# A change to a kernel

A Trainium2 kernel in raw Bass. Each change is traced through the code before it is run; then its result is given, and at the end why.

## The inputs

From the reference program:

~~~python
D_MODEL = 1024
BATCH = 1
SEQ = 512
DEPTH = 1
D_MIX = D_MODEL
DA_HEADS = 4
DA_HEAD_DIM = 64
DA_VAL_DIM = 2 * DA_HEAD_DIM
DA_QK = DA_HEADS * 2 * DA_HEAD_DIM
DA_WIDTH = DA_HEADS * DA_VAL_DIM
ML_HEADS = 4
ML_HEAD_DIM = (D_MIX - DA_WIDTH) // ML_HEADS
ML_WIDTH = ML_HEADS * ML_HEAD_DIM
ML_CONV = 4
ML_CHUNK = 64
IN_SPLITS = (DA_QK, DA_QK, DA_WIDTH, ML_WIDTH, ML_WIDTH, ML_WIDTH, ML_WIDTH, ML_HEADS, ML_HEADS)
N_IN = sum(IN_SPLITS)
MEM_LEN = 256
X_HEADS = 4
X_HEAD_DIM = D_MODEL // X_HEADS
N_GROUPS = 4
EXPERTS_PER_GROUP = 8
N_EXPERTS = N_GROUPS * EXPERTS_PER_GROUP
TOP_K = 2
D_EXPERT = 512
MOE_BLOCK = 128
Q_BLOCK = 128
ROPE_THETA = 10000.0
EPS = 1e-6
DEPTH_2 = 2
N_A = DEPTH_2 // 2
N_B = DEPTH_2 - N_A
CONV_CH = D_MODEL
CONV_W = 3
HEAD_DIM = 64
N_HEADS = D_MODEL // HEAD_DIM
N_KV_HEADS = 4
GROUP = N_HEADS // N_KV_HEADS
WINDOW = 128
BLOCK = 128
ROT_DIM = HEAD_DIM // 4
ROPE_THETA_2 = 500000.0
NEG_INF = -1e30
_drawn_inputs = setup_inputs
def setup_inputs(seed=0):
    out = dict(first_inputs(seed))
    for name, value in second_inputs(seed + 1).items():
        if name != "x":
            out[name + "_2"] = value
    return out
def setup_inputs(seed=0):
    import zlib
    import numpy as np
    out = dict(_drawn_inputs(seed))
    spreads = {}
    factors = {'ml_conv_b': 2.809,
     'ml_norm_g': 2.915,
     'norm_x_g': 4.585,
     'norm_mem_g': 5.724,
     'b_router_group': 3.744,
     'b_router_expert': 4.88,
     'ln_a_2': 2.677,
     'ln_kv_2': 8.0,
     'k_norm_2': 8.0,
     'ln_b_2': 8.0,
     'q_norm_2': 8.0,
     'sinks_2': 64.0}
    for name, (base, spread) in spreads.items():
        noise = np.random.default_rng([zlib.crc32(name.encode()), seed]).standard_normal(out[name].shape)
        drawn = base * np.exp(spread * noise) if base else spread * noise
        out[name] = jnp.asarray(drawn.astype(out[name].dtype))
    for name, factor in factors.items():
        out[name] = (out[name] * factor).astype(out[name].dtype)
    return out
~~~

## The kernel

This version passes the check below. Parts that the changes do not touch are left out, as marked.

~~~python
import math
from contextlib import ExitStack
import numpy as np
import concourse.bass as bass
from concourse import mybir
F32 = mybir.dt.float32
F32R = mybir.dt.float32r
BF16 = mybir.dt.bfloat16
I32 = mybir.dt.int32
U32 = mybir.dt.uint32
ALU = mybir.AluOpType
ACT = mybir.ActivationFunctionType
AX = mybir.AxisListType
P = 128
D = 1024
SEQ = 512
NT = SEQ // P
KD = D // P
MEM = 256
# ... lines 20 to 42 left out
CONST_COLS = [("ident", P), ("mask_qk", P), ("mask_kq", P), ("rot", P), ("before", P), ("ones", P),
# ... lines 44 to 51 left out
def shape_constants():
# ... lines 53 to 57 left out
    put("ident", np.eye(P))
# ... lines 59 to 156 left out
def second_plan():
# ... lines 158 to 166 left out
    def uses(engine, whats, opens=True, closes=True):
        for what in whats:
            if opens:
                opened.append(what)
                by[what] = engine
            if closes:
                closed.append(what)
    turned = lambda t: [("x5_t", t, b) for b in range(2)]
    uses("dve", [("wa", 0, t) for t in range(NT)], closes=False)
    for t in range(NT):
        uses("dve", [("wa", 1, t)], closes=False)
        closed += [("wa", 0, t), ("wa", 1, t)]
        if t >= 1:
            uses("dve", turned(t - 1))
    uses("act", [("kv", t) for t in range(NT - 1)], closes=False)
    uses("dve", turned(NT - 1))
    uses("act", [("kv", NT - 1)], closes=False)
    closed += [("kv", t) for t in range(NT)]
    uses("act", [("q", n, t) for n in range(2) for t in range(NT)])
# ... lines 186 to 195 stand in the diff
        if i >= 4:
            uses("dve", [("wv", i - 4)])
        if i in OUT_AT:
            uses("dve", [("wb",) + OUT_AT[i]])
    uses("dve", [("wb", n, NT - 1) for n in range(2)])
# ... lines 201 to 208 left out
        self.filled = filled
        self.after = after
        self.emptied = of_engine
def number(opened, closed, by, base, act0, dve0):
# ... lines 213 to 217 left out
    filled = {what: base + n + 1 for n, what in enumerate(closed)}
    uses = {}
    for n, what in enumerate(opened):
        if what[0] == "skip":
            continue
        last = opened[n - 8] if n >= 8 else None
        if last and last[0] == "skip":
            last = opened[n - 16]
        after = (by[last], emptied[last]) if last else None
        uses[what] = Use(n, what, by[what], filled[what], after, emptied[what])
    return uses, count["act"], count["dve"]
# ... lines 229 to 234 left out
def build(nc, a, out):
# ... lines 236 to 238 left out
    V, _, _ = number(*second_plan(), n1, act1, dve1)
    ctx = ExitStack()
    with ctx:
# ... lines 242 to 244 left out
        def sem(name):
            if name not in sems:
                sems[name] = ctx.enter_context(nc.semaphore(name))
            return sems[name]
# ... lines 249 to 255 left out
        X = sb("X", NT * D)
        XN = region("XN", NT * D)
        HT = region("HT", KD * SEQ)
# ... lines 259 to 262 left out
        B2 = sb("B2", NT * SEQ)
# ... lines 264 to 276 left out
        ident = const("ident")
# ... lines 278 to 291 left out
        ss, ms, root, rstd = col(80), col(80), col(80), col(80)
# ... lines 293 to 297 left out
        def f3(t, shape, at=0):
            n = int(np.prod(shape))
            v = t[:, at:at + n]
            if len(shape) == 2:
                return v.rearrange("p (a b) -> p a b", a=shape[0])
            return v.rearrange("p (a b c) -> p a b c", a=shape[0], b=shape[1])
        x_rows, xn, hT = f3(X, (NT, D)), f3(XN, (NT, D)), f3(HT, (KD, SEQ))
# ... lines 305 to 312 left out
        moT = f3(B2, (HEADS, SEQ))
# ... lines 314 to 324 left out
        sdT = f3(HT, (2, NT, SEQ))
        mem_rows = f3(A1, (MT, D))
        memT, mem_lo = f3(A0, (KD, MEM)), f3(A0, (KD, MEM), KD * MEM)
        lowT = f3(ring[4], (KD, SEQ))
        y2_lo = f3(A0, (KD, SEQ))
        xqT, xkT, xv_rows = f3(A0, (KD, SEQ)), f3(B2, (KD, MEM)), f3(B0, (MT, D))
        xe = f3(E, (4, MEM))
        xn2, spare2 = f3(A0, (NT, D)), f3(B1, (2, D))
        pT = f3(B1, (2, MT, SEQ))
        w_slot = [[ring[1], ring[3], A1], [ring[0], ring[2], ring[4]], [XN, HT, A0]]
# ... lines 335 to 341 left out
        tab_w = B2[:, 2 * ITEMS:3 * ITEMS]
        router_w = f3(B2, (KD, GROUPS + EXPERTS), 256)
        sel1h = f3(B2, (2, NT, EXPERTS), 600)
        selb = f3(B2, (NT, EXPERTS), 860)
        rw = B2[:, 1000:2048]
# ... lines 347 to 353 left out
        bank_filled = sem("bank_filled")
        emptied = {"act": sem("emptied_by_act"), "dve": sem("emptied_by_dve")}
        def wait_emptied(eng, use):
            eng.wait_ge(emptied[use.by], use.emptied)
# ... lines 358 to 361 left out
        def w_cols(w, c0, n=512):
            return w.rearrange("(p k) n -> p k n", k=KD)[:, :, c0:c0 + n]
        def w_nat(w, c0, n=512):
            return w.rearrange("(k p) n -> p k n", p=P)[:, :, c0:c0 + n]
# ... lines 366 to 370 left out
        sel8 = f3(B2, (2 * NT, EXPERTS), 600)
# ... lines 372 to 383 left out
        y_back = [f3(XN if t < 2 else A0, (2, D), 2048 * (t % 2)) for t in range(NT)]
        g_fin, g_a_row = B0[:, 0:D], B0[:, D:2 * D]
        x3g = [y_back[t][:, 1, :] for t in range(NT)]
        cbuf, zbuf = f3(B2, (4, SEQ)), f3(B0, (4, SEQ))
        vbuf = f3(B1, (4, SEQ + CONV2 - 1))
        cacc = f3(E, (4, SEQ))
        xn5, spare5 = f3(E, (2, D)), f3(B2, (2, D))
        k_rows, v_rows2 = f3(B0, (NT * WKV, WD)), f3(B0, (NT, WKV * WD), NT * WKV * WD)
        q_rows = f3(XN, (NT, D))
        sq_buf = f3(E, (4, SEQ))
        k_dup, k2T = f3(B2, (NT, 2 * WKV * WD)), f3(B1, (WKV, SEQ))
        q2T, zT = f3(A0, (KD, SEQ)), f3(A1, (KD, SEQ))
        wS = f3(HT, (4, 4, 2 * P))
        wpT = f3(E, (2, 2, 4 * P))
        yT2 = f3(XN, (KD, SEQ))
        w_in = a["w_in"][0]
        w_a, w_b = a["w_in_a_2"][0], a["w_in_b_2"][0]
        chunk_list, chunk_no = [], {}
        chunk_gain = {"kv": g_kv, "q0": g_b, "q1": g_b, "zz0": g_b, "zz1": g_b}
        split_by_dve = ("c0", "u0", "kv", "q0", "q1", "zz0", "zz1", "wb0", "wb1")
        def add_chunk(name, src, us, last, by_half=True):
            chunk_no[name] = len(chunk_list)
            chunk_list.append((src, us[last].filled, by_half))
        add_chunk("dq", w_cols(w_in, 0), U, ("qk", 3), False)
        add_chunk("dk", w_cols(w_in, 512), U, ("qk", 7), False)
        add_chunk("dv", w_cols(w_in, 1024), U, ("dv", 3), False)
        for n, name in enumerate(("mq", "mk", "mv", "mo")):
            add_chunk(name, w_cols(w_in, 1536 + 512 * n), U, ("proj", 4 * n + 3), False)
        for n in range(2):
            add_chunk(f"wo{n}", w_nat(a["w_out"][0], 512 * n), U, ("wo", n, 3))
        for n in range(2):
            add_chunk(f"xk{n}", w_cols(a["w_xk"][0], 512 * n), U, ("xk", 4 * n + 3))
        for n in range(2):
            add_chunk(f"xv{n}", w_cols(a["w_xv"][0], 512 * n), U, ("xv", n, MT - 1))
        for n in range(2):
            add_chunk(f"xq{n}", w_cols(a["w_xq"][0], 512 * n), U, ("xq", 4 * n + 3))
        for n in range(2):
            add_chunk(f"xw{n}", w_nat(a["w_xo"][0], 512 * n), U, ("xw", n, 3), n == 0)
        first_chunks = len(chunk_list)
        for n in range(2):
            for f, name in ((1, "c"), (2, "u"), (3, "z"), (0, "b")):
                add_chunk(f"{name}{n}", w_cols(w_a, D * f + 512 * n), V, (name, 4 * n + 3), name != "c" or n > 0)
        for n in range(2):
            add_chunk(f"wa{n}", w_nat(a["w_out_a_2"][0], 512 * n), V, ("wa", n, 3), n == 0)
        add_chunk("kv", w_cols(a["w_kv_2"], 0), V, ("kv", 3))
# ... lines 429 to 435 stand in the diff
        by_dve = [c for name, c in chunk_no.items() if name in split_by_dve]
        w_loaded = [sem(f"w_loaded{q}") for q in range(4)]
        w_high_ready, w_split, w_split_dve = sem("w_high_ready"), sem("w_split"), sem("w_split_dve")
        first_half_read = sem("first_half_read")
        def quarter(g, high):
# ... lines 441 to 473 left out
        def _(sp):
# ... lines 475 to 482 left out
            for c in range(first_chunks):
# ... lines 484 to 487 left out
                if c == 0:
                    sp.dma_start(w_gates, w_cols(w_in, 3584, 8)).then_inc(sem("w_gates_loaded"), 16)
# ... lines 490 to 530 left out
            for n, c in enumerate(("c0", "u0")):
# ... lines 532 to 563 left out
        def _(pool):
# ... lines 565 to 595 left out
            def low_parts(c0, c1):
                for c in range(c0, c1):
# ... lines 598 to 675 left out
                        .then_inc(sem("ov_stored"), 16)
                    pool.wait_ge(sem("ov_stored"), 16 * k)
            pool.nop().then_inc(sem("rows_stored"), 1)
            low_parts(first_chunks, len(chunk_list))
            for j in range(16):
                n = 2 * P if j // WKV else P
                c = 8 * (j % 2)
                pool.wait_ge(sem("w_recip_ready"), j + 1)
                S = wS[:, j % 4, :, 0:n]
                pool.tensor_tensor(S, S, rz[:, c + 4:c + 8].unsqueeze(2).to_broadcast([P, 4, n]), ALU.mult)\
                    .then_inc(sem("wp_ready"), 1)
        @block.tensor
        def _(pe):
            done = [0]
            def fill(us, *what):
                u = us[what]
                assert u.opened == done[0], what
                done[0] += 1
                if u.after:
                    pe.wait_ge(emptied[u.after[0]], u.after[1])
                return bank[u.bank]
            def spin(o, n):
                for _ in range(n):
                    pe.matmul(o[:, 0:2 * P], ident, cst[:, 0:2 * P], start=True, stop=True)
# ... lines 700 to 708 left out
            def split_gemm(o, lhs, rhs):
                for k in range(KD):
                    last = passes(o, lhs, rhs, k, k == 0, k == KD - 1)
                return last.then_inc(bank_filled, 1)
            def weights(c):
                def part(k, c0=0, c1=512):
                    g = 2 * c + k // 4
                    return quarter(g, True)[:, k % 4, c0:c1], quarter(g, False)[:, k % 4, c0:c1]
                return part
            def chunk(name):
                c = chunk_no[name]
                wait_split(pe, c, 1)
                return weights(c)
            def gemm_by_half(name, us, fills, n, lhs, rhs, second_half=None):
                c = chunk_no[name]
                part = weights(c)
                outs = [fill(us, *f)[:, 0:n] for f in fills]
# ... lines 726 to 739 left out
            def to_cols(name, us, fills, hi, lo, n=SEQ):
                gemm_by_half(name, us, fills, n, lambda m, part, k: part(k, P * m, P * m + P),
                             lambda m, part, k: (hi[:, k, :], lo[:, k, :]))
            def cols(k, c0=0, c1=SEQ):
                return hT[:, k, c0:c1], lowT[:, k, c0:c1]
            def turn(us, name, src, ready):
                for k in range(KD):
                    o = fill(us, name, k)
                    for t in range(NT):
                        if k == 0:
                            pe.wait_ge(ready, t + 1)
                        last = pe.transpose(o[:, P * t:P * t + P], src[:, t, k:D:KD], ident)
# ... lines 752 to 755 left out
            outs = [fill(U, "qk", j)[:, :] for j in range(HEADS)]
# ... lines 757 to 764 left out
            split_gemm(fill(U, "gate")[0:GATE_M, :], lambda k: (w_gates_split[0][:, k, :], w_gates_split[1][:, k, :]), cols)
            def rotate(j):
                o = fill(U, "qk_rot", j)
                wait_emptied(pe, U["qk", j])
                pe.matmul(o[:, :], const("rot"), qkT[:, j, :], start=True, stop=True).then_inc(bank_filled, 1)
            w = chunk("dk")
            for m in range(HEADS):
                rotate(m)
                split_gemm(fill(U, "qk", HEADS + m)[:, :], lambda k: w(k, P * m, P * m + P), cols)
            w = chunk("dv")
            for t in range(NT):
                rotate(HEADS + t)
                split_gemm(fill(U, "dv", t)[:, :], lambda k: cols(k, P * t, P * t + P), w)
            for i in range(16 + 3):
                if i < 16:
                    h, qb = divmod(i, NT)
                    n = P * (qb + 1)
                    for m in range(2):
                        o = fill(U, "ds", i, m)
# ... lines 784 to 787 left out
                    w = chunk(("mq", "mk", "mv", "mo")[i // 4])
                    m = i % 4
                    o = fill(U, "proj", i)
                    if 8 <= i < 12:
                        split_gemm(o[:, :], lambda k: cols(k, P * m, P * m + P), w)
                    else:
                        split_gemm(o[:, :], lambda k: w(k, P * m, P * m + P), cols)
                if 2 <= i < 18:
                    j = i - 2
                    o = fill(U, "da_t", j)
                    pe.wait_ge(sem("da_ready"), j + 1)
                    for kb in range(j % NT + 1):
                        last = pe.transpose(o[:, P * kb:P * kb + P], e_buf[:, j % 2, 0, P * kb:P * kb + P], ident)
                    last.then_inc(bank_filled, 1)
                if i >= 3:
                    j = i - 3
                    h, qb = divmod(j, NT)
                    o = fill(U, "do", j)
# ... lines 806 to 808 left out
            o = fill(U, "gates_t")
            pe.wait_ge(sem("gates_ready"), 1)
            for v, src in enumerate((g_bb, g_ex)):
                for t in range(NT):
                    last = pe.transpose(o[:, 16 * v + 4 * t:16 * v + 4 * t + 4], src[:, P * t:P * t + P],
                                        ident[0:HEADS, 0:HEADS])
# ... lines 815 to 819 left out
            def turn_y(m):
                o = fill(U, "y_t", m)
                pe.wait_ge(sem("y_rows_ready"), m + 1)
                for t in range(NT):
                    src = o_rows[:, t, m, :] if m < 4 else hm_rows[:, t, m - 4, :]
                    last = pe.transpose(o[:, P * t:P * t + P], src, ident)
                last.then_inc(bank_filled, 1)
            for h in range(HEADS + 1):
                if h < HEADS:
                    pe.matmul(fill(U, "m_row", h)[:, :], pick[:, P * h:P * h + P], g_M, start=True, stop=True)\
                      .then_inc(bank_filled, 1)
                    for kb in range(NT):
                        o = fill(U, "ms", h, kb)
# ... lines 833 to 837 left out
                if h >= 1:
                    for qb in range(NT):
                        o = fill(U, "mh", h - 1, qb)
# ... lines 841 to 846 left out
            def out_half(outs, n, t, h):
                part = weights(chunk_no[f"wo{n}"])
                for k in range(4 * h, 4 * h + 4):
                    last = passes(outs[t], lambda k: (yT[:, k, P * t:P * t + P], lowT[:, k, P * t:P * t + P]), part, k,
                                  k == 0, k == KD - 1)
                return last
            outs = [[fill(U, "wo", 0, t)[:, :] for t in range(NT)]]
# ... lines 854 to 862 left out
            outs.append([fill(U, "wo", 1, t)[:, :] for t in range(NT)])
# ... lines 864 to 892 left out
            for i in range(16 + 4):
# ... lines 894 to 905 left out
                if cross_out(i):
                    h, d = cross_out(i)
                    c0 = MEM * h + P * d
# ... lines 909 to 949 left out
            o = fill(U, "table")
# ... lines 951 to 956 left out
            def turn_rows(q, b):
                for k in range(4):
                    last = pe.transpose(bank[b][:, P * k:P * k + P], xg[q][:, k:512:4], ident)
# ... lines 960 to 971 left out
            def turn_gated(b):
                for k in range(4):
                    last = pe.transpose(bank[4 + b][:, SLOTS * k:SLOTS * k + SLOTS], gg[b][0:SLOTS, k:512:4],
                                        ident[0:SLOTS, 0:SLOTS])
# ... lines 976 to 1038 left out
            def turn_x4(t):
                for b in range(2):
                    o = fill(V, "x4_t", t, b)
# ... lines 1042 to 1045 left out
                    for k in range(4):
                        last = pe.transpose(o[:, P * k:P * k + P], y_back[t][:, 0, 4 * b + k:D:KD], ident)
# ... lines 1048 to 1050 left out
            outs = [fill(V, "c", j) for j in range(4)]
            part = chunk("c0")
            spin(outs[0], 4)
            for h in range(2):
                wait_emptied(pe, V["x4_t", 2 * h + 1, 1])
                at = slice(2 * P * h, 2 * P * h + 2 * P)
                for j, o in enumerate(outs):
                    for k in range(KD):
                        last = passes(o[:, at], lambda k: part(k, P * j, P * j + P),
                                      lambda k: (hT[:, k, at], lowT[:, k, at]), k, k == 0, k == KD - 1)
# ... lines 1061 to 1064 left out
            for n in range(2):
                for name in ("cuzb" if n else "uzb"):
                    to_cols(f"{name}{n}", V, [(name, 4 * n + m) for m in range(4)], hT, lowT)
# ... lines 1068 to 1072 left out
            def turn_tile(t):
                pe.wait_ge(sem("x5n_ready"), t + 1)
                for b in range(2):
                    o = fill(V, "x5_t", t, b)
                    for k in range(4):
                        last = pe.transpose(o[:, P * k:P * k + P], xn5[:, t % 2, 4 * b + k:D:KD], ident)
                    last.then_inc(bank_filled, 1)
            wa = [weights(chunk_no[f"wa{n}"]) for n in range(2)]
            outs = [fill(V, "wa", 0, t)[:, :] for t in range(NT)]
# ... lines 1082 to 1088 left out
            for t in range(NT):
                half_rows(outs[t], wa[0], yT, y2_lo, t, 1).then_inc(bank_filled, 1)
                o = fill(V, "wa", 1, t)[:, :]
# ... lines 1092 to 1099 left out
            for t in range(NT):
                if t == NT - 1:
                    turn_tile(t)
                outs.append(fill(V, "kv", t)[:, :])
                wait_emptied(pe, V["x5_t", t, 1])
                last = half_rows(outs[t], kv, hT, lowT, t, 0)
            last.then_inc(first_half_read, 1)
            wait_split(pe, chunk_no["kv"], 1)
            for t in range(NT):
                half_rows(outs[t], kv, hT, lowT, t, 1).then_inc(bank_filled, 1)
            for n in range(2):
                to_rows(f"q{n}", V, [("q", n, t) for t in range(NT)], hT, lowT)
            to_cols("zz0", V, [("zz", m) for m in range(4)], hT, lowT)
            pe.wait_ge(sem("k2_ready"), 1)
            for g in range(WKV):
                o = fill(V, "k_t", g)
                for t in range(NT):
                    last = pe.transpose(o[:, P * t:P * t + P], k_dup[:, t, P * g:P * g + P], ident)
                last.then_inc(bank_filled, 1)
            pe.wait_ge(sem("q2_ready"), 1)
            for p in range(8):
                o = fill(V, "q_t", p)
# ... lines 1122 to 1128 stand in the diff
            def out_block(n, t):
                o = fill(V, "wb", n, t)[:, :]
                w = chunk(f"wb{n}")
                pe.wait_ge(sem("y3_low_ready"), 4 * t + 4)
                split_gemm(o, lambda k: (yT2[:, k, P * t:P * t + P], lowT[:, k, P * t:P * t + P]), w)
            for i in range(16 + 4):
                if i < 16:
                    nb, g = divmod(i, WKV)
                    k0, n = (P * (nb - 1), 2 * P) if nb else (0, P)
                    outs = [fill(V, "ws", i, hh) for hh in range(2)]
                    mask = band16[:, 2 * P - n:].unsqueeze(1).to_broadcast([P, 2, n])
                    for hh in range(2):
                        pe.matmul(outs[hh][:, 0:2 * n].rearrange("p (r k) -> p r k", r=2), ident16, mask,
                                  start=True, stop=False, skip_group_check=True)
                    for pr in range(2):
                        for hh in range(2):
                            r = slice(64 * hh, 64 * hh + 64)
                            last = pe.matmul(outs[hh][:, n * pr:n * pr + n], q2T[r, 2 * g + pr, P * nb:P * nb + P],
# ... lines 1147 to 1152 stand in the diff
                    pe.wait_ge(sem("wp_ready"), j + 1)
                    for kt in window_tiles(j):
                        o = fill(V, "wp", j, kt)
                        for q in range(4):
                            c0 = P * (kt - (nb == 0))
                            last = pe.transpose(o[:, P * q:P * q + P], wS[:, j % 4, q, c0:c0 + P], ident)
                        last.then_inc(bank_filled, 1)
                if i >= 4:
                    j = i - 4
                    nb, g = divmod(j, WKV)
                    o = fill(V, "wv", j)
                    kts = window_tiles(j)
                    for kt in kts:
                        wait_emptied(pe, V["wp", j, kt])
# ... lines 1167 to 1178 left out
        def _(act):
            done = emptied["act"]
            def filled(u):
                act.wait_ge(bank_filled, u.filled)
                return bank[u.bank]
            summed = [0]
            def sums(src, t, c, out_=None):
                n = summed[0]
                summed[0] += 1
                if out_ is None:
                    act.wait_ge(sem("ss_ready"), n - 1)
                    out_ = E[:, D * (n % 2):D * (n % 2) + D]
# ... lines 1191 to 1194 left out
            def roots(c0, c1):
                rooted[0] += 1
                act.wait_ge(sem("ms_ready"), rooted[0])
                act.activation(root[:, c0:c1], ms[:, c0:c1], ACT.Sqrt).then_inc(sem("root_ready"), 1)
# ... lines 1199 to 1202 left out
            def high_half(name, h):
# ... lines 1204 to 1208 left out
                if name in chunk_gain:
                    gain = chunk_gain[name]
                    for k in range(4):
                        last = act.activation(r32(hi[:, k, :]), raw[:, k, :], ACT.Copy,
                                              scale=gain[:, 4 * h + k:4 * h + k + 1])
                else:
                    last = act.activation(r32(hi), raw, ACT.Copy)
                last.then_inc(w_high_ready, 1)
            def high_cols(us, name, gain):
                for k in range(KD):
                    o = filled(us[name, k])
                    act.activation(r32(hT[:, k, :]), o[:, :], ACT.Copy, scale=gain[:, k:k + 1])\
                       .then_inc(sem("high_ready"), 1)
            act.wait_ge(sem("one_ready"), 1)
            act.activation(root[:, 79:80], ms[:, 79:80], ACT.Sqrt)
# ... lines 1224 to 1228 left out
            for k in range(KD):
                o = filled(U["x_t", k])
                act.activation(r32(hT[:, k, :]), o[:, :], ACT.Copy, scale=g_mix[:, k:k + 1])\
# ... lines 1232 to 1234 left out
                act.activation(r32(hi), lo, ACT.Copy).then_inc(sem("dq_high_ready"), 1)
            high_parts("dk")
            for j in range(HEADS):
                o = filled(U["qk", j])
                act.activation(qkT[:, j, :], o[:, :], ACT.Copy).then_inc(done, 1)
            act.wait_ge(sem("gate_abs_ready"), 1)
            act.activation(g_ex, g_l, ACT.Exp).then_inc(act_step, 1)
# ... lines 1242 to 1244 left out
            act.activation(lam_s[:, 2:4], lam_s[:, 0:2], ACT.Exp).then_inc(sem("lam_exp_ready"), 1)
            high_parts("dv")
            for j in range(HEADS, 2 * HEADS):
                o = filled(U["qk", j])
                act.activation(qkT[:, j, :], o[:, :], ACT.Copy).then_inc(done, 1)
            high_parts("mq")
            for t in range(NT):
                o = filled(U["dv", t])
                act.activation(dv_rows[:, t, :], o[:, :], ACT.Copy).then_inc(done, 1)
            act.wait_ge(sem("qk_rotated"), 2 * HEADS)
            for i in range(16 + 3):
                if i < 16 and i % 4 == 0:
                    high_parts(("mk", "mv", "mo", "wo0")[i // 4])
                if i < 16:
# ... lines 1259 to 1263 left out
                    for m in range(2):
                        c = 2 * (i % 2) + m
                        o = filled(U["ds", i, m])
                        act.activation(e_buf[:, i % 2, m, 0:n], o[:, 0:n], ACT.Exp, bias=neg[:, c:c + 1],
                                       scale=DA_DIM ** -0.5, accum_out=zsum[:, c:c + 1]).then_inc(done, 1)
                    if i < 8:
                        o = filled(U["proj", i])
                        act.activation(mqkT[:, i, :], o[:, :], ACT.Copy).then_inc(done, 1)
                    elif i >= 12:
                        o = filled(U["proj", i])
                        act.activation(moT[:, i - 12, :], o[:, :], ACT.Copy).then_inc(done, 1)
                if i >= 3:
# ... lines 1276 to 1278 left out
                    act.activation(o_rows[:, qb, h, :], o[:, 0:P], ACT.Copy).then_inc(act_step, 1)
                    act.wait_ge(act_step, 2 + j)
                    act.activation(o[:, 0:P], o[:, 0:P], ACT.Square, accum_out=ss[:, 32 + j:33 + j]).then_inc(done, 1)
                if i == 13:
                    act.wait_ge(sem("conv_done"), 8)
                    for m in range(8):
                        act.activation(mqkT[:, m, :], mqkT[:, m, :], ACT.Silu).then_inc(sem("silu_ready"), 1)
            def high_y(m):
                o = filled(U["y_t", m])
                act.activation(r32(yT[:, m, :]), o[:, :], ACT.Copy, scale=g_sub_s).then_inc(sem("high_ready"), 1)
            wait_emptied(act, U["gates_t",])
            act.activation(em, mT, ACT.Exp, scale=-1.0).then_inc(sem("em_ready"), 1)
            for h in range(HEADS):
                o = filled(U["m_row", h])
                act.wait_ge(sem("diag_ready"), h + 1)
                for kb in range(NT):
# ... lines 1295 to 1298 left out
                    if kb < NT - 1:
                        rest = act.activation(d_buf[:, n % 2, P:SEQ - P * kb], o[:, P * kb + P:SEQ], ACT.Exp, bias=bias)
                        if kb == NT - 2:
                            rest.then_inc(done, 1)
                    act.activation(d_buf[:, n % 2, 0:P], arg_diag[:, h % 2, P * kb:P * kb + P], ACT.Exp,
# ... lines 1304 to 1322 left out
            for m in range(4, 8):
                wait_emptied(act, U["y_t", m])
                act.activation(r32(yT[:, m, :]), lowT[:, m, :], ACT.Copy).then_inc(sem("high_ready"), 1)
# ... lines 1326 to 1328 left out
            for k in range(KD // 2):
                o = filled(U["mem_t", k])
                for kk in range(2):
                    last = act.activation(r32(memT[:, 2 * k + kk, :]), o[:, MEM * kk:MEM * kk + MEM], ACT.Copy,
# ... lines 1333 to 1339 left out
            for m in range(8):
# ... lines 1341 to 1343 left out
                act.activation(xkT[:, m, :], o[:, 0:MEM], ACT.Copy).then_inc(done, 1)
            high_cols(U, "x1_t", g_x)
            high_parts("xv1")
            for n in range(2):
                if n == 1:
                    high_parts("xq0")
                for t in range(MT):
                    o = filled(U["xv", n, t])
                    act.activation(xv_rows[:, t, 512 * n:512 * n + 512], o[:, :], ACT.Copy).then_inc(done, 1)
            high_parts("xq1")
            for m in range(8):
                if m == 4:
                    high_parts("xw0")
                    act.activation(root[:, 79:80], ms[:, 79:80], ACT.Exp)
                o = filled(U["xq", m])
                act.activation(xqT[:, m, :], o[:, :], ACT.Copy, scale=1.0 / 16).then_inc(done, 1)
            for i in range(16 + 4):
                if i in (4, 8):
                    high_half("xw1", i // 8)
                if i < 16:
# ... lines 1364 to 1368 left out
                    act.activation(xe[:, i % 4, :], o[:, 0:MEM], ACT.Exp, bias=neg[:, c:c + 1],
                                   accum_out=zsum[:, c:c + 1]).then_inc(done, 1)
                if cross_out(i):
                    h, d = cross_out(i)
                    o = filled(U["xo", h, d])
                    act.activation(r32(yT[:, 2 * h + d, :]), o[:, :], ACT.Copy).then_inc(sem("high_ready"), 1)
            for t in range(NT + 1):
# ... lines 1376 to 1378 left out
                if t >= 1:
                    o = filled(U["x2_t", t - 1, 0])
                    act.activation(hT[:, 0:4, P * t - P:P * t], o[:, :].rearrange("p (k q) -> p k q", k=4), ACT.Copy)\
# ... lines 1382 to 1385 left out
            act.activation(pexp[:, :, 0:GROUPS + 1], dif[:, :, 0:GROUPS + 1], ACT.Exp).then_inc(sem("pexp_ready"), 1)
            h_done, g_turned = sem("h_done"), sem("g_turned")
            def silu(b):
                return act.activation(sil[b][SLOTS:P, :], bank[2 + b][0:SLOTS, :], ACT.Silu)
            def gated_cols(b):
                return act.activation(gT[b], bank[4 + b][:, 0:4 * SLOTS].rearrange("p (k s) -> p k s", k=4), ACT.Copy)
# ... lines 1392 to 1415 left out
            high_parts("c0", "u0")
            act.activation(root[:, 79:80], ms[:, 79:80], ACT.Sqrt)
# ... lines 1418 to 1423 left out
            def high_x4(t):
                for b in range(2):
                    o = filled(V["x4_t", t, b])
                    act.activation(r32(hT[:, 4 * b:4 * b + 4, P * t:P * t + P]),
                                   o[:, :].rearrange("p (k q) -> p k q", k=4), ACT.Copy).then_inc(sem("high_ready"), 1)
# ... lines 1429 to 1443 left out
            for t in range(NT):
                act.wait_ge(sem("x4n_ready"), t + 1)
                act.activation(x_rows[:, t, :], x3g[t], ACT.Copy, scale=rstd[:, 16 + 2 * t:17 + 2 * t])\
                   .then_inc(sem("x4_ready"), 1)
            for n in range(2):
                js = range(4 * n, 4 * n + 4)
                for j in js:
# ... lines 1451 to 1453 left out
                    act.activation(cbuf[:, j % 4, :], o[:, :], ACT.Copy).then_inc(done, 1)
                high_parts(f"z{n}", f"b{n}")
                for j in js:
# ... lines 1457 to 1459 left out
                    act.activation(zbuf[:, j % 4, :], o[:, :], ACT.Silu).then_inc(done, 1)
                high_parts(("c1", "wa0")[n])
                for j in js:
                    wait_emptied(act, V["b", j])
                    act.activation(r32(yT[:, j, :]), y2_lo[:, j, :], ACT.Copy).then_inc(sem("high_ready"), 1)
                high_parts(("u1", "wa1")[n])
            def high_tile(t):
                for b in range(2):
                    o = filled(V["x5_t", t, b])
                    act.activation(r32(hT[:, 4 * b:4 * b + 4, P * t:P * t + P]),
                                   o[:, :].rearrange("p (k q) -> p k q", k=4), ACT.Copy).then_inc(sem("high_ready"), 1)
# ... lines 1471 to 1481 left out
            for t in range(NT):
                o = filled(V["kv", t])
                act.activation(k_rows[:, WKV * t:WKV * t + WKV, :], o[:, 0:256].rearrange("p (g d) -> p g d", g=WKV),
                               ACT.Copy)
                act.activation(v_rows2[:, t, :], o[:, 256:512], ACT.Copy)
                act.activation(sq_buf[:, t, 0:256], o[:, 0:256], ACT.Square).then_inc(done, 1)
            roots(0, 16)
            for n in range(2):
                high_parts(("q1", "zz0")[n])
                for t in range(NT):
                    o = filled(V["q", n, t])
                    act.wait_ge(sem("sq_used"), NT * n + t + 1)
                    act.activation(q_rows[:, t, 512 * n:512 * n + 512], o[:, :], ACT.Copy)
# ... lines 1495 to 1497 left out
            high_parts("zz1")
            for m in range(4):
                o = filled(V["zz", m])
                act.activation(zT[:, m, :], o[:, :], ACT.Silu).then_inc(done, 1)
            high_half("wb0", 0)
# ... lines 1503 to 1512 stand in the diff
                v = lambda t: t[:, 2 * g:2 * g + 2, P * nb:P * nb + P]
                act.activation(r32(v(yT2)), v(lowT), ACT.Copy).then_inc(sem("high_ready"), 1)
            def high_piece(p):
                g = 2 * chunk_no["wb1"] + p // 4
                if p % 4 == 0:
                    act.wait_ge(w_loaded[g % 4], 16 * (g // 4 + 1))
                    wait_half_read(act, g - 4)
                act.activation(r32(quarter(g, True)[:, p % 4, :]), quarter(g, False)[:, p % 4, :], ACT.Copy)\
                   .then_inc(sem("wb1_high_ready"), 1)
# ... lines 1522 to 1527 stand in the diff
                    for hh in range(2):
                        o = filled(V["ws", i, hh])
                        for pr in range(2):
                            q = 2 * hh + pr
                            c = 8 * (i % 2) + q
                            last = act.activation(wS[:, i % 4, q, 0:n], o[:, n * pr:n * pr + n], ACT.Exp,
                                                  bias=neg[:, c:c + 1], scale=WD ** -0.5, accum_out=zsum[:, c:c + 1])
# ... lines 1535 to 1540 stand in the diff
                    o = filled(V["wp", j, 0])
# ... lines 1542 to 1549 stand in the diff
            def filled(u):
                dve.wait_ge(bank_filled, u.filled)
                return bank[u.bank]
            def own(ins):
                then_own(dve, ins, dve_step, dve_n)
            ss_total, ms_total = [0], [0]
            def rstds(n_sums, spans):
# ... lines 1557 to 1560 left out
                for c0, c1, width in spans:
                    last = dve.tensor_scalar(ms[:, c0:c1], ss[:, c0:c1], 1.0 / width, EPS, ALU.mult, ALU.add)
                last.then_inc(sem("ms_ready"), 1)
                dve.wait_ge(sem("root_ready"), ms_total[0])
                own(dve.reciprocal(rstd[:, spans[0][0]:spans[-1][1]], root[:, spans[0][0]:spans[-1][1]]))
            def normalise(c0, ready):
                for t in range(NT):
                    dve.tensor_scalar(xn[:, t, :], x_rows[:, t, :], rstd[:, c0 + t:c0 + t + 1], None, ALU.mult)\
# ... lines 1569 to 1573 left out
            def low_cols(us, name, gain):
                for k in range(KD):
                    o = filled(us[name, k])
                    wait_high()
                    dve.scalar_tensor_tensor(r32(lowT[:, k, :]), o[:, :], gain[:, k:k + 1], r32_read(hT[:, k, :]),
                                             ALU.mult, ALU.subtract).then_inc(done, 1)
            dve.memset(ms[:, 79:80], 1.0).then_inc(sem("one_ready"), 1)
            for t in range(NT):
                rstds(1, [(t, t + 1, D)])
# ... lines 1583 to 1587 left out
            for s in range(2):
                own(dve.tensor_scalar(r32(w_gates_split[s]), ident[:, 0:GATE_M].unsqueeze(1).to_broadcast([P, KD, GATE_M]),
# ... lines 1590 to 1682 left out
            def normalise_o(m):
                if m == 0:
                    dve.wait_ge(sem("root_ready"), ms_total[0])
                    own(dve.reciprocal(rstd[:, 32:48], root[:, 32:48]))
# ... lines 1687 to 1689 left out
            def low_y(m):
                o = filled(U["y_t", m])
                wait_high()
                dve.scalar_tensor_tensor(r32(lowT[:, m, :]), o[:, :], g_sub_s, r32_read(yT[:, m, :]), ALU.mult,
# ... lines 1694 to 1990 left out
            def normalise_x4(t):
# ... lines 1992 to 1994 left out
                own(dve.tensor_scalar(ms[:, c + 1:c + 2], ss[:, 20 + t:21 + t], 1.0 / D, None, ALU.mult))
# ... lines 1996 to 1999 left out
                own(dve.reciprocal(rstd[:, c:c + 2], root[:, c:c + 2]))
# ... lines 2001 to 2004 left out
            def low_x4(t):
                for b in range(2):
# ... lines 2007 to 2009 left out
                    dve.tensor_tensor(r32(lowT[at]), o[:, :].rearrange("p (k q) -> p k q", k=4), r32_read(hT[at]),
                                      ALU.subtract).then_inc(done, 1)
            summed = ss_total[0]
            for h in range(2):
                low_half("c0", h)
# ... lines 2015 to 2046 left out
            def low_tile(t):
                for b in range(2):
# ... lines 2049 to 2051 left out
                    dve.tensor_tensor(r32(lowT[at]), o[:, :].rearrange("p (k q) -> p k q", k=4), r32_read(hT[at]),
                                      ALU.subtract).then_inc(done, 1)
            for t in range(NT):
# ... lines 2055 to 2058 left out
                rstds(1, [(24 + t, 25 + t, D)])
# ... lines 2060 to 2069 left out
            own(dve.tensor_copy(ident16, ident))
# ... lines 2071 to 2081 left out
            def unit(v, c0, gain, n):
                own(dve.tensor_tensor(v, v, rstd[:, c0:c0 + n].unsqueeze(2).to_broadcast([P, n, WD]), ALU.mult))
# ... lines 2084 to 2098 left out
            dup = f3(B2, (NT * WKV, 2, WD))
# ... lines 2100 to 2117 left out
            for h in range(2):
                low_half("zz1", h)
# ... lines 2120 to 2124 left out
            def low_of(j):
# ... lines 2126 to 2128 left out
                dve.tensor_tensor(r32(v(lowT)), v(lowT), r32_read(v(yT2)), ALU.subtract).then_inc(sem("y3_low_ready"), 1)
# ... lines 2130 to 2133 left out
            def low_piece(p):
                g = 2 * chunk_no["wb1"] + p // 4
                dve.wait_ge(sem("wb1_high_ready"), p + 1)
                lo = quarter(g, False)[:, p % 4, :]
                last = dve.tensor_tensor(r32(lo), lo, r32_read(quarter(g, True)[:, p % 4, :]), ALU.subtract)
                if p % 4 == 3:
                    last.then_inc(w_split_dve, 1)
            for i in range(16 + 5):
# ... lines 2142 to 2169 left out
                    if j >= 2:
                        dve.wait_ge(bank_filled, V["wv", j - 2].filled)
                    o = filled(V["wp", j, 1])
                    dve.tensor_copy(wpT[:, j % 2, 1, :], o[:, :]).then_inc(done, 1)
                if 4 <= i <= 19:
# ... lines 2175 to 2188 stand in the diff
    import concourse.bacc as bacc
    from concourse.bass_utils import run_bass_kernel_spmd
    nc = bacc.Bacc("TRN2", target_bir_lowering=False, num_devices=1)
    arrays, a = {}, {}
    given = {name: np.ascontiguousarray(inputs[name]) for name in INS}
# ... lines 2194 to 2197 left out
    out = nc.dram_tensor("out_0", (1, SEQ, D), F32, kind="ExternalOutput").ap()
# ... lines 2199 to 2201 left out
~~~

## The check

Each version is built for the chip and then run in the instruction-level simulator with its race detector on. The run must end, and the outputs must be finite and agree with the reference within bounds. A version can fail by a data race, a semaphore race, a deadlock, NaN or inf, wrong values, a read of memory that it has not written, or a refusal by the build. The simulator fills memory that was never written with NaN and refuses most reads of bytes that still belong to an earlier tile.

## Change 1, to the kernel above

~~~diff
--- before.py
+++ after.py
@@ -186,10 +186,11 @@
     uses("act", [("zz", m) for m in range(4)])
     uses("dve", [("k_t", g) for g in range(WKV)])
     uses("act", [("q_t", p) for p in range(8)])
-    uses("act", [("zz", m) for m in range(4, 8)])
     for i in range(16 + 4):
         if i < 16:
             uses("act", [("ws", i, 0), ("ws", i, 1)])
+        if i < 4:
+            uses("act", [("zz", 4 + i)])
         if 3 <= i < 19:
             for kt in window_tiles(i - 3):
                 uses("dve" if kt else "act", [("wp", i - 3, kt)])
@@ -429,7 +430,7 @@
         for n in range(2):
             add_chunk(f"q{n}", w_cols(w_b, 512 * n), V, ("q", n, 3))
         for n in range(2):
-            add_chunk(f"zz{n}", w_cols(w_b, D + 512 * n), V, ("zz", 4 * n + 3))
+            add_chunk(f"zz{n}", w_cols(w_b, D + 512 * n), V, ("zz", 4 * n + 3), n == 0)
         for n in range(2):
             add_chunk(f"wb{n}", w_nat(a["w_out_b_2"][0], 512 * n), V, ("wb", n, 3), False)
         by_pool = [c for name, c in chunk_no.items() if name != "dq" and name not in split_by_dve]
@@ -1122,7 +1123,6 @@
                 for t in range(NT):
                     last = pe.transpose(o[:, P * t:P * t + P], q_rows[:, t, P * p:P * p + P], ident)
                 last.then_inc(bank_filled, 1)
-            to_cols("zz1", V, [("zz", m) for m in range(4, 8)], hT, lowT)
             wait_emptied(pe, V["k_t", WKV - 1])
             wait_emptied(pe, V["q_t", 7])
             pe.wait_ge(sem("mask16_ready"), 1)
@@ -1147,6 +1147,10 @@
                                              k2T[r, g, k0:k0 + n], start=False, stop=True, skip_group_check=True)
                             if pr == 1:
                                 last.then_inc(bank_filled, 1)
+                if i < 4:
+                    o = fill(V, "zz", 4 + i)[:, :]
+                    w = chunk("zz1")
+                    split_gemm(o, lambda k: w(k, P * i, P * i + P), lambda k: (hT[:, k, :], lowT[:, k, :]))
                 if 3 <= i < 19:
                     j = i - 3
                     nb, g = divmod(j, WKV)
@@ -1503,10 +1507,8 @@
             for p in range(8):
                 o = filled(V["q_t", p])
                 act.activation(q2T[:, p, :], o[:, :], ACT.Copy).then_inc(done, 1)
+            act.activation(root[:, 78:79], ident[:, 0:1], ACT.Exp)
             high_half("wb0", 1)
-            for m in range(4, 8):
-                o = filled(V["zz", m])
-                act.activation(zT[:, m, :], o[:, :], ACT.Silu).then_inc(done, 1)
             def high_of(j):
                 nb, g = divmod(j, WKV)
                 wait_emptied(act, V["wv", j])
@@ -1522,6 +1524,9 @@
             for i in range(16 + 5):
                 if i < 16:
                     n = 2 * P if i // WKV else P
+                    if i == 4:
+                        wait_emptied(act, V["zz", 7])
+                        act.activation(zT[:, 4:8, :], zT[:, 4:8, :], ACT.Silu).then_inc(sem("zz_ready"), 1)
                     if i >= 4:
                         act.wait_ge(bank_filled, V["wp", i - 4, 1].filled)
                     act.wait_ge(sem("w_max_ready"), i + 1)
@@ -1535,6 +1540,9 @@
                         last.then_inc(done, 1)
                     c = 4 * (i % 2)
                     act.activation(stat[:, 16 + c:20 + c], stat[:, c:c + 4], ACT.Exp).then_inc(sem("w_exp_ready"), 1)
+                if i < 4:
+                    o = filled(V["zz", 4 + i])
+                    act.activation(zT[:, 4 + i, :], o[:, :], ACT.Copy).then_inc(done, 1)
                 if 7 <= i < 19:
                     j = i - 3
                     act.wait_ge(bank_filled, V["wv", j - 2].filled)
@@ -1542,8 +1550,9 @@
                     act.activation(wpT[:, j % 2, 0, :], o[:, :], ACT.Copy).then_inc(done, 1)
                 if i >= 5:
                     high_of(i - 5)
-                if 2 <= i < 10:
-                    high_piece(i - 2)
+                if 6 <= i < 10:
+                    for p in range(2):
+                        high_piece(2 * (i - 6) + p)
         @block.vector
         def _(dve):
             done = emptied["dve"]
@@ -2175,14 +2184,18 @@
                     j = i - 4
                     nb, g = divmod(j, WKV)
                     o = filled(V["wv", j])
-                    wait_emptied(dve, V["zz", 7])
+                    if g >= 2:
+                        dve.wait_ge(sem("zz_ready"), 1)
+                    else:
+                        wait_emptied(dve, V["zz", 3])
                     dve.tensor_tensor(lowT[:, 2 * g:2 * g + 2, P * nb:P * nb + P],
                                       o[:, 0:256].rearrange("p (r q) -> p r q", r=2),
                                       zT[:, 2 * g:2 * g + 2, P * nb:P * nb + P], ALU.mult).then_inc(done, 1)
                 if 5 <= i < 20:
                     low_of(i - 5)
-                if 3 <= i < 11:
-                    low_piece(i - 3)
+                if 7 <= i < 11:
+                    for p in range(2):
+                        low_piece(2 * (i - 7) + p)
             for n in range(2):
                 add_out(n, NT - 1)
 def kernel(**inputs):
~~~

### Trace

1. The hunks in order.
   - `second_plan`: the block of `("zz", 4..7)` after `q_t` goes. Each of `zz 4..7` now opens after `ws i` for i < 4, which shifts later banks and counts.
   - `add_chunk("zz1")`: `by_half` becomes False.
   - PE, before the window loop: `to_cols("zz1", ...)` removed.
   - PE, inside the loop: for i < 4, `split_gemm` into `zz 4+i`, reading `hT`, `lowT` and the `zz1` weights.
   - ACT, before the loop: a dummy Exp into `root[:, 78:79]`; the four Silu evacuations are removed.
   - ACT, i == 4: in-place Silu on `zT[:, 4:8, :]`, which increments `zz_ready`.
   - ACT, i < 4: Copy evacuation of `zz 4+i`.
   - ACT: `high_piece` runs in pairs at i = 6..9.
   - DVE: the `zT` wait is split by g; `low_piece` runs in pairs at i = 7..10.

2. Bank plan. Eight uses back from `zz 4` are `ws 0,1`, `ws 0,0`, `q_t 7`, `q_t 6`, `q_t 5`, `q_t 4`, `q_t 3`, `q_t 2`, so its fill waits for `q_t 2` to be emptied. For `zz 5` the walk runs `ws 1,1`, `ws 1,0`, `zz 4`, `ws 0,1`, `ws 0,0`, `q_t 7`, `q_t 6`, `q_t 5`, giving `q_t 5`. For `zz 6` it gives `ws 0,0`, and for `zz 7` it gives `ws 1,0`. Plan order at i = 3 is ws, zz, wp. PE has the same order, and `fill` asserts it. ACT empties ws and then zz in each iteration, so its counts match the plan. At i = 4 ACT waits for `wp 0` only after `zz 7` has been evacuated. No cycle shows here.

3. Weights. `by_half=False` makes the release of the `zz1` quarters follow `V["zz", 7].filled`. The user is `wb1`, two chunks later: `wait_half_read(act, g - 4)` sits in `high_piece`, first called at i = 6. By then PE has passed its i = 3 without needing `wb1`. `high_half("wb0", 1)` depends on `zz0`, which finished before. `high_piece` covers p = 0..7 at i = 6..9, and `low_piece` covers the same p at i = 7..10, each behind `wb1_high_ready`. ACT never waits on a low piece in the printed lines. The bodies of `wait_half_read` and `wait_split` are left out, but no disagreement appears.

4. `zT`. ACT copies `zz 4+i` into `zT[:, 4+i, :]`, waits on its own completion count through `wait_emptied(act, V["zz", 7])`, and then applies Silu in place and increments `zz_ready` once. DVE with g = 2 or 3 reads `zT[:, 4:8]` behind `zz_ready` >= 1. With g = 0 or 1 it reads `zT[:, 0:4]` behind `zz 3`. The halves are disjoint, so this closes.

5. `lowT`. Does DVE overwrite `lowT` while the moved gemm still reads it? The first write is at i = 4, j = 0, into `lowT[:, 0:2, 0:128]`, behind `filled(V["wv", 0])`. PE issues `wv 0` at i = 4, after `zz 7` at i = 3. The Trainium skill's TensorE page says matmuls complete in program order, so a `bank_filled` value covering `wv 0` covers `zz 7` too. `lowT` is safe.

6. `hT`, the gemm's other moving operand. The views are `hT = f3(HT, (KD, SEQ))` in `x_rows, xn, hT = ...`, covering columns 0..4095 of `HT`, and `wS = f3(HT, (4, 4, 2 * P))`, which is 4 * 4 * 256 = 4096 columns of the same `HT`. The window loop's softmax numerators are therefore written over `hT`. Question: is each `zz1` matmul's read of `hT` ordered before the `wS` writes?

7. Trip i = 0. PE issues `ws 0,0` and `ws 0,1`, each incrementing `bank_filled`, and then `split_gemm` for `zz 4`, which reads `hT[:, k, :]` for k = 0..7. ACT at i = 0 waits for `w_max_ready` >= 1 and `filled(V["ws", 0, hh])`. It then writes `wS[:, 0, q, 0:n]` with n = 128, which is `HT` columns 256q..256q+127 for q = 0..3. Those columns lie in `hT[:, 0, :]` (0..511) and `hT[:, 1, :]` (512..1023). ACT's `bank_filled` threshold is that of `ws 0,1`, one short of `zz 4`. The row maxima behind `w_max_ready` come from the ws scores; the DVE lines that produce them are left out, but a wait there on `zz 4` is not visible. PE in turn waits only for `q_t 2` and for the `zz1` weight split before `zz 4`, neither of which follows ACT's Exp. The read and the write are ordered in neither direction by printed lines.

8. Before the change, `to_cols("zz1", ...)` stood ahead of every ws fill. A `bank_filled` value covering `ws 0,0` then implied all `hT` reads were done by in-order matmul completion. Moving the gemm after ws removed exactly that implication.

9. Trips i = 1 and later. `zz 5` reads all eight k slices, columns 0..1023 included, and its fill waits only for `q_t 5`; ACT's writes of i = 0 and of i = 1 (columns 1024..2047) are both loose against it. `zz 6` waits for `ws 0,0` to be emptied, so by then the Exp results of q = 0, 1 are certainly in columns 0..127 and 256..383. The gemm then multiplies exponentials instead of the normalised activations. `zz 7` at i = 3 reads further overwritten columns. So finite wrong gate values for heads 8..15 would follow on a chip as well, even were the accesses not flagged. Pool's `tensor_tensor(S, S, ...)` on `wS[:, 0]` also touches those columns with no tie to `zz 5`.

10. Could an omitted DVE wait rescue it? Ordering the i = 0 write after `zz 4` alone would still leave `zz 5..7` reading overwritten columns, and `zz 7` would need ACT's very first Exp to come after it. But `zz 6` itself needs `ws 0,0` emptied by that Exp, so no such wait could hold for all four without a deadlock. The damage to `hT` is independent of hidden lines.

11. The remaining additions. The dummy Exp writes the column `root[:, 78:79]` from `ident`, both SBUF fp32, and is legal on ScalarE. The new gemm outputs are whole 512-column banks with their own start flag, each opened in a bank whose previous user has been emptied. Neither adds a fault.

12. Weighing up. The loop is expected to run to its end, with `hT` in `HT` being written as `wS` by ACT while PE still reads it for `zz 4` and `zz 5`. That unordered overlap is met first, at i = 0, and the race detector should report it ahead of the output comparison. Wrong values from `zz 6` and `zz 7` on a chip are the consequence ranked second.

Verdict before the run: it fails with a data race (chance of passing: 3 in 100).

### Result

The version failed with a data race.

~~~text
RaceCondition: Single-core race (core 0)
WRITE(HT) without proper synchronization with prior op READ(HT_rounded) which is PE instruction #4669, but this WRITE is only synchronized with PE instructions through #4638.
Prior Instruction I-5989 :  PE Matmult wait:S[w_split_dve]>=14 out=[dt.float32@bank1_set:[[512, 128], [1, 512]]] in=[dt.float32r@HT_rounded_set:[[4096, 128], [1, 512]], dt.float32r@ring3_rounded_set+128:[[4096, 128], [1, 128]]] start_tensor_calc=True stop_tensor_calc=False tile_size=(128, 128) tile_position=(0, 0) 
Current Instruction I-7712 : ACT Activation wait:S[bank_filled]>=341 out=[dt.float32@HT_set:[[4096, 128], [1, 128]], dt.float32@small_set+1059:[[1504, 128], [1, 1]]] in=[dt.float32@bank4_set:[[512, 128], [1, 128]], dt.float32@small_set+1043:[[1504, 128], [1, 1]], 0.125, 0] func=ActivationFunctionType.Exp 
~~~

## Trying a fix

Steps 6, 7 and 9 found this. ACT's Exp write of 128 `HT` columns, behind `bank_filled>=341`, covers PE only through #4638, while PE #4669 reads 512 `HT_rounded` columns for `zz1`. A repair must keep the first four `wS` slots off `hT`; in `XN`, `q_rows` is dead and `yT2` comes later.

~~~diff
--- before.py
+++ after.py
@@ -396,4 +396,7 @@
         q2T, zT = f3(A0, (KD, SEQ)), f3(A1, (KD, SEQ))
         wS = f3(HT, (4, 4, 2 * P))
+        wS_first = f3(XN, (4, 4, 2 * P))
+        def scores_of(i):
+            return wS_first if i < 4 else wS
         wpT = f3(E, (2, 2, 4 * P))
         yT2 = f3(XN, (KD, SEQ))
@@ -683,5 +686,5 @@
                 c = 8 * (j % 2)
                 pool.wait_ge(sem("w_recip_ready"), j + 1)
-                S = wS[:, j % 4, :, 0:n]
+                S = scores_of(j)[:, j % 4, :, 0:n]
                 pool.tensor_tensor(S, S, rz[:, c + 4:c + 8].unsqueeze(2).to_broadcast([P, 4, n]), ALU.mult)\
                     .then_inc(sem("wp_ready"), 1)
@@ -1160,5 +1163,5 @@
                         for q in range(4):
                             c0 = P * (kt - (nb == 0))
-                            last = pe.transpose(o[:, P * q:P * q + P], wS[:, j % 4, q, c0:c0 + P], ident)
+                            last = pe.transpose(o[:, P * q:P * q + P], scores_of(j)[:, j % 4, q, c0:c0 + P], ident)
                         last.then_inc(bank_filled, 1)
                 if i >= 4:
@@ -1536,5 +1539,5 @@
                             q = 2 * hh + pr
                             c = 8 * (i % 2) + q
-                            last = act.activation(wS[:, i % 4, q, 0:n], o[:, n * pr:n * pr + n], ACT.Exp,
+                            last = act.activation(scores_of(i)[:, i % 4, q, 0:n], o[:, n * pr:n * pr + n], ACT.Exp,
                                                   bias=neg[:, c:c + 1], scale=WD ** -0.5, accum_out=zsum[:, c:c + 1])
                         last.then_inc(done, 1)
~~~

Trips 0 to 3 leave `hT` alone, and at i = 4 ACT has waited for `zz 7` before it writes `HT`. In `XN`, `q_rows` was read by PE before `ws 0`, and `high_of(j)` writes `yT2` over slot j only after `wv` j, hence after its transposes. No space is added. The risks are a left-out user of `wS` or `XN`, and a later fault in the weight ring or the bank counts that this race hid. Chance of passing: 82 in 100.

The patched version passed the check.

The run confirms that moving slots 0..3 to `XN` passes with the `zz1` gemm still in the loop; the patched version was not run on a chip. The patch cures the fault and gives up no printed overlap. "must keep the first four `wS` slots off `hT`" is too strong: by the printed bank plan, slots 2 and 3 could instead wait for `zz 7`. That nothing else uses `XN` there guesses at left-out lines.

## Why change 1 failed

Bytes still to be read need an ordering before another engine overwrites them; this rests on the code and the race message. In the kernel before the change, `to_cols("zz1", ...)` preceded every `ws` fill. A count covering `ws 0,0` therefore covered all `hT` reads, since matmuls complete in program order (TensorE page).

A chip would be harmed: engines synchronise only by semaphores, and `zz 6` waits for `ws 0,0` to be emptied, so it reads exponentials on any schedule (not run).

The trace in hindsight. The forecast was right. Steps 6 to 8 decided it. One slip, in step 7: "ACT's `bank_filled` threshold is that of `ws 0,1`, one short of `zz 4`". The first Exp's `bank_filled` wait is for `ws 0,0`, two short; only the hh = 1 Exps have a `bank_filled` wait for `ws 0,1`. The race stands either way. The message names the `zz 5` read, which step 9 covers. The bank walk in step 2 recounts correctly. Step 7 left open the DVE lines behind `w_max_ready`; the message settles that they do not order the reported read. Step 9's wrong values come from the same overlap, and the patched version lacks it. Its range "heads 8..15" is too wide as a certainty: only `zz 6` and `zz 7` (heads 12..15) must read overwritten columns, while `zz 4` and `zz 5` (heads 8..11) depend on timing. Steps 3 and 11 leaned on left-out wait bodies and on the `root` column being free there; the patched version keeps both.

To carry over. When a gemm is moved later into a loop, list every view of its operand buffers and check that each write the loop makes through another view is ordered after the moved reads, not merely after an earlier matmul. Where a moved read itself has to wait for such a write, no added wait can help, and the write can go to other bytes or the gemm stay where it was.
